# A change to a kernel

A Trainium2 kernel in Tile for eight cores. Each change is traced through the code before it is run; then its result is given, and at the end why.

## The inputs

From the reference program:

~~~python
D_MODEL = 1024
BATCH = 1
SEQ = 1024
DEPTH = 1
D_MIX = D_MODEL
D_CONV = D_MIX // 2
N_CONV_HEADS = 8
CONV_WIDTH = 31
D_POOL = D_MIX - D_CONV
POOL_WINDOWS = (2, 4, 8, 16)
N_POOL_GROUPS = len(POOL_WINDOWS)
POOL_GROUP_DIM = D_POOL // N_POOL_GROUPS
D_IN = 2 * D_CONV + D_POOL
D_FF = 2816
FFN_CONV_WIDTH = 3
EPS = 1e-6
kernel_name = "hybrid_conformer_pool_convffn_block"
_drawn_inputs = setup_float32
def setup_float32(seed: int = 0) -> dict:
    key = jax.random.key(0)
    ks = jax.random.split(key, 17)
    f32 = jnp.float32
    L = DEPTH
    def nrm(k, shape, scale):
        return jax.random.normal(k, shape, f32) * scale
    return {
        "x": jax.random.normal(ks[0], (BATCH, SEQ, D_MODEL), f32),
        "norm_mix_g": 1.0 + nrm(ks[1], (L, D_MODEL), 0.05),
        "w_in": nrm(ks[2], (L, D_MODEL, D_IN), D_MODEL ** -0.5),
        "conv_a_w": nrm(ks[3], (L, CONV_WIDTH, D_CONV), CONV_WIDTH ** -0.5),
        "conv_a_b": nrm(ks[4], (L, D_CONV), 0.02),
        "ln_a_g": 1.0 + nrm(ks[5], (L, D_CONV), 0.05),
        "ln_a_b": nrm(ks[6], (L, D_CONV), 0.02),
        "pool_w": nrm(ks[7], (L, N_POOL_GROUPS, POOL_GROUP_DIM, POOL_GROUP_DIM), POOL_GROUP_DIM ** -0.5),
        "pool_scale": 1.0 + nrm(ks[8], (L, D_POOL), 0.1),
        "w_out": nrm(ks[9], (L, D_MIX, D_MODEL), D_MIX ** -0.5),
        "norm_ffn_g": 1.0 + nrm(ks[10], (L, D_MODEL), 0.05),
        "w_up": nrm(ks[11], (L, D_MODEL, 2 * D_FF), D_MODEL ** -0.5),
        "conv_f_w": nrm(ks[12], (L, FFN_CONV_WIDTH, D_FF), FFN_CONV_WIDTH ** -0.5),
        "conv_f_b": nrm(ks[13], (L, D_FF), 0.02),
        "w_down": nrm(ks[14], (L, D_FF, D_MODEL), D_FF ** -0.5),
        "norm_final_g": 1.0 + nrm(ks[15], (D_MODEL,), 0.05),
    }
def setup_float32(seed=0):
    import zlib
    import numpy as np
    out = dict(_drawn_inputs(seed))
    spreads = {}
    factors = {'conv_a_b': 3.925, 'ln_a_b': 7.258, 'conv_f_b': 6.64}
    for name, (base, spread) in spreads.items():
        noise = np.random.default_rng([zlib.crc32(name.encode()), seed]).standard_normal(out[name].shape)
        drawn = base * np.exp(spread * noise) if base else spread * noise
        out[name] = __import__('jax').numpy.asarray(drawn.astype(out[name].dtype))
    for name, factor in factors.items():
        out[name] = (out[name] * factor).astype(out[name].dtype)
    return out
def setup_inputs():
    return {k: jnp.asarray(v).astype(jnp.bfloat16) for k, v in setup_float32(0).items()}
~~~

## The kernel

This version passes the check below. Lines that stand in the diff are not repeated here, as marked.

~~~python
import ml_dtypes
import numpy as np
from concourse import mybir, bass
from concourse.masks import make_identity
from concourse.replica_groups import get_cc_xor_peer_info
BF = mybir.dt.bfloat16
F32 = mybir.dt.float32
ACT = mybir.ActivationFunctionType
ALU = mybir.AluOpType
ET = mybir.EngineType
EPS = 1e-6
WINDOWS = (2, 4, 8, 16)
FFH = 1408
NT = 11
TABW = 2 * 288
def input_shard_spec():
    return {
        "w_down": (None, "core_a", None),
        "conv_f_w": (None, None, "core_a"),
        "conv_f_b": (None, "core_a"),
        "conv_a_w": (None, None, "hbm"),
        "conv_a_b": (None, "hbm"),
        "pool_w": (None, "hbm", None, None),
        "pool_scale": (None, "hbm"),
    }
def _table():
    t = np.zeros((8, 128, TABW), np.float32)
    for r in range(8):
        first = r < 2
        for gs in range(2):
            w = WINDOWS[2 * (r % 2) + gs]
            base = 288 * gs
            for o in range(-2, 256):
                if first and o < 0:
                    continue
                cnt = min(o + 1, w) if first else w
                for s in range(o - w + 1, o + 1):
                    if first and s < 0:
                        continue
                    v = 1.0 / cnt - (1.0 if s == o else 0.0)
                    if s < 0:
                        for j in range(4):
                            t[r, 32 * j + 32 + s, base + o + 2] = v
                    elif s < 128:
                        if o < 143:
                            t[r, s, base + 17 + o] = v
                    else:
                        t[r, s - 128, base + 160 + o - 128] = v
    return t.reshape(8 * 128, TABW).astype(ml_dtypes.bfloat16)
def _masks():
    t = np.ones((8, 128, 2), np.float32)
    t[0:2, :, 0] = 0.0
    t[0, :, 1] = 0.0
    return t.reshape(8 * 128, 2)
def kernel(tc, ins, outs):
    nc = tc.nc
    PE = nc.tensor
# ... lines 58 to 69 stand in the diff
        def peer(arm, x):
            p = get_cc_xor_peer_info(arm.logical, x, node_id_4=arm.node_id_4)
            return dict(pid=p.peer_pid, routing_id=p.peer_routing_id, dma_engine_mask=p.peer_dma_mask)
        def rows(nm):
# ... lines 74 to 79 stand in the diff
        vt1 = sb.tile([64, 128], BF, name="vt1")
        vt2 = sb.tile([62, 128], BF, name="vt2")
# ... lines 82 to 119 stand in the diff
        wv = sb.tile([128, 8, FFH], BF, name="wv")
        wd = sb.tile([128, NT, 1024], BF, name="wd", tag="wbig")
        wdd = ins["w_down"][0].rearrange("(k p) n -> p k n", p=128)
        gfin = sb.tile([128, 1024], BF, name="gfin")
# ... lines 124 to 148 stand in the diff
        V.memset(Wp[:], 0.0)
# ... lines 150 to 157 stand in the diff
        rbF = sb.tile([128, 2, 130], F32, name="rbF")
        precv = sb.tile([128, 2, 1024], BF, name="precv")
# ... lines 160 to 175 stand in the diff
                A.activation(Wp[32 * s:32 * s + 32, :, :, q0:8].rearrange("p j c q -> p j q c"),
# ... lines 177 to 303 stand in the diff
                V.tensor_copy(t[:, 0:2], pv[:, bass.ds(hv * 2 + c, 2)])
                V.tensor_copy(t[:, 2:4], pv[:, bass.ds(c + 2 - hv * 2, 2)])
            px = [bank(i, [128, 3, 130], F32, f"px{i}") for i in range(3)]
# ... lines 307 to 399 stand in the diff
            G.tensor_tensor(out=r2[:], in0=v2[:], in1=mhalf[:, 0:2], op=ALU.pow)
            dg2 = sb.tile([128, 130], F32, name="dg2")
            V.tensor_scalar(out=dg2[:, 2:130], in0=ident[:], scalar1=r2[:, 1:2], scalar2=None, op0=ALU.mult)
# ... lines 403 to 480 stand in the diff
~~~

## The check

Each version is built for the chip and then run in the instruction-level simulator with its race detector on. The run must end, and the outputs must be finite and agree with the reference within bounds. A version can fail by a data race, a semaphore race, a deadlock, NaN or inf, wrong values, a read of memory that it has not written, or a refusal by the build. The simulator fills memory that was never written with NaN and refuses most reads of bytes that still belong to an earlier tile. Tile gives a tile its slot at its first write; tiles of one tag take their slots in the order in which the code first writes them, while other ready work may be reordered; a deadlock over slots is found when the kernel is built.

## Change 1, to the kernel above

~~~diff
--- before.py
+++ after.py
@@ -58,12 +58,13 @@
     V = nc.vector
     A = nc.scalar
     G = nc.gpsimd
+    SP = nc.sync
     tab_d = nc.inline_tensor(_table(), name="postab")
     msk_d = nc.inline_tensor(_masks(), name="posmask")
     with (
         tc.tile_pool(name="sb", bufs=1) as sb,
         tc.tile_pool(name="ps", bufs=1, space=bass.MemoryType.PSUM) as ps,
-        tc.manual_schedule(engines={ET.PE}),
+        tc.manual_schedule(engines={ET.PE, ET.DVE, ET.Activation, ET.Pool, ET.SP}),
     ):
         def bank(i, shape, dt=F32, name=None):
             return ps.tile(shape, dt, tag=f"b{i}", name=name or f"bk{i}")
@@ -74,6 +75,12 @@
             return ins[nm][0].rearrange("(k p) -> k p", p=128)
         def after(dma, inst):
             tc.add_manual_dep(dma.ins, inst.ins.name, mybir.DependencyInfo(mybir.DependencyClass.Sync, mybir.DependencyReason.DATA), reason="load pacing")
+        def mm(out, lhsT, rhs, start, stop):
+            return PE.matmul(out, lhsT, rhs, start=start, stop=stop, skip_group_check=True)
+        def scaled(eng, out, in_, col):
+            if eng is A:
+                return A.activation(out, in_, ACT.Copy, scale=col)
+            return eng.tensor_scalar(out=out, in0=in_, scalar1=col, scalar2=None, op0=ALU.mult)
         ident = sb.tile([128, 128], BF, name="ident")
         make_identity(nc, ident[:])
         vt0 = sb.tile([8, 128], BF, name="vt0")
@@ -82,38 +89,38 @@
         A.dma_start(out=vt0[:], in_=rows("norm_mix_g"))
         A.dma_start(out=vt2[:], in_=ins["conv_a_w"][0].rearrange("k (c p) -> (k c) p", p=128))
         A.preload_act_table_set("silu_and_others")
-        for r0, nm, n in ((0, "norm_ffn_g", 8), (8, "conv_a_b", 2), (10, "pool_scale", 2), (12, "ln_a_g", 4), (16, "ln_a_b", 4), (20, "conv_f_b", 11)):
+        small = [(0, "norm_ffn_g", 8), (8, "conv_a_b", 2), (10, "pool_scale", 2), (12, "ln_a_g", 4), (16, "ln_a_b", 4), (20, "conv_f_b", 11)]
+        for r0, nm, n in small[:3]:
             G.dma_start(out=vt1[r0:r0 + n, :], in_=rows(nm))
-        G.dma_start(out=vt1[31:64, :], in_=ins["conv_f_w"][0].rearrange("k (c p) -> (k c) p", p=128))
-        pid = nc.sync.partition_id()
+        pid = SP.partition_id()
         xp = sb.tile([128, 2, 1024], BF, name="xp")
         xh = sb.tile([32, 1024], BF, name="xh")
-        nc.sync.dma_start(out=xp[:, 0, :], in_=ins["x"][0, bass.ds((pid // 2) * 256, 128), :])
-        nc.sync.dma_start(out=xp[:, 1, :], in_=ins["x"][0, bass.ds((pid // 2) * 256 + 128, 128), :])
-        nc.sync.dma_start(out=xh[:], in_=ins["x"][0, bass.ds((((pid // 2) + 3) % 4) * 256 + 224, 32), :])
+        SP.dma_start(out=xp[:, 0, :], in_=ins["x"][0, bass.ds((pid // 2) * 256, 128), :])
+        SP.dma_start(out=xp[:, 1, :], in_=ins["x"][0, bass.ds((pid // 2) * 256 + 128, 128), :])
+        SP.dma_start(out=xh[:], in_=ins["x"][0, bass.ds((((pid // 2) + 3) % 4) * 256 + 224, 32), :])
         tabm = sb.tile([128, 2], F32, name="tabm")
         w_in = sb.tile([128, 8, 3, 256], BF, name="w_in", tag="wbig")
         wi = ins["w_in"][0].rearrange("(k p) n -> p k n", p=128)
         hs = pid % 2
         for j, c in ((0, 512), (1, 0), (2, 1024)):
             for k in (0, 4):
-                nc.sync.dma_start(out=w_in[:, k:k + 4, j, :], in_=wi[:, k:k + 4, bass.ds(hs * 256 + c, 256)])
+                SP.dma_start(out=w_in[:, k:k + 4, j, :], in_=wi[:, k:k + 4, bass.ds(hs * 256 + c, 256)])
             if j == 0:
-                nc.sync.dma_start(out=tabm[:], in_=msk_d[bass.ds(pid * 128, 128), :])
+                SP.dma_start(out=tabm[:], in_=msk_d[bass.ds(pid * 128, 128), :])
         tab = sb.tile([128, TABW], BF, name="tab")
-        nc.sync.dma_start(out=tab[:], in_=tab_d[bass.ds(pid * 128, 128), :])
+        SP.dma_start(out=tab[:], in_=tab_d[bass.ds(pid * 128, 128), :])
         pw = sb.tile([128, 2, 128], BF, name="pw")
-        nc.sync.dma_start(out=pw[:], in_=ins["pool_w"][0].rearrange("g c d -> c g d"))
+        SP.dma_start(out=pw[:], in_=ins["pool_w"][0].rearrange("g c d -> c g d"))
+        xo = sb.tile([128, 1024], BF, name="xo")
+        xo2 = sb.tile([2, 1024], BF, name="xo2")
+        SP.dma_start(out=xo[:], in_=ins["x"][0, bass.ds(pid * 128, 128), :])
+        SP.dma_start(out=xo2[:], in_=ins["x"][0, bass.ds(((pid + 7) % 8) * 128 + 126, 2), :])
         w_out = sb.tile([128, 8, 1024], BF, name="w_out")
         wo = ins["w_out"][0].rearrange("(k p) n -> p k n", p=128)
-        nc.sync.dma_start(out=w_out[:, 4:6, :], in_=wo[:, bass.ds(hs * 2 + 4, 2), :])
-        nc.sync.dma_start(out=w_out[:, 6:8, :], in_=wo[:, bass.ds(6 - hs * 2, 2), :])
-        xo = sb.tile([128, 1024], BF, name="xo")
-        xo2 = sb.tile([2, 1024], BF, name="xo2")
-        nc.sync.dma_start(out=xo[:], in_=ins["x"][0, bass.ds(pid * 128, 128), :])
-        nc.sync.dma_start(out=xo2[:], in_=ins["x"][0, bass.ds(((pid + 7) % 8) * 128 + 126, 2), :])
-        nc.sync.dma_start(out=w_out[:, 0:2, :], in_=wo[:, bass.ds(hs * 2, 2), :])
-        nc.sync.dma_start(out=w_out[:, 2:4, :], in_=wo[:, bass.ds(2 - hs * 2, 2), :])
+        SP.dma_start(out=w_out[:, 4:6, :], in_=wo[:, bass.ds(hs * 2 + 4, 2), :])
+        SP.dma_start(out=w_out[:, 6:8, :], in_=wo[:, bass.ds(6 - hs * 2, 2), :])
+        SP.dma_start(out=w_out[:, 0:2, :], in_=wo[:, bass.ds(hs * 2, 2), :])
+        SP.dma_start(out=w_out[:, 2:4, :], in_=wo[:, bass.ds(2 - hs * 2, 2), :])
         half = pid // 4
         wu = ins["w_up"][0].rearrange("(k p) n -> p k n", p=128)
         wg = sb.tile([128, 8, FFH], BF, name="wg")
@@ -124,25 +131,22 @@
         def load_up(c0, cn, inst=None):
             s, n = c0 * 128, cn * 128
             for w, o in ((wg, 0), (wv, 2816)):
-                d = nc.sync.dma_start(out=w[:, :, s:s + n], in_=wu[:, :, bass.ds(half * FFH + (o + s), n)])
+                d = SP.dma_start(out=w[:, :, s:s + n], in_=wu[:, :, bass.ds(half * FFH + (o + s), n)])
                 if inst is not None:
                     after(d, inst)
         def load_down(c0, cn):
-            nc.sync.dma_start(out=wd[:, c0:c0 + cn, :], in_=wdd[:, c0:c0 + cn, :])
+            SP.dma_start(out=wd[:, c0:c0 + cn, :], in_=wdd[:, c0:c0 + cn, :])
         load_up(0, 2)
         hv = V.partition_id() % 2
         ha = A.partition_id() % 2
-        eye4 = sb.tile([128, 32], BF, name="eye4")
-        for s in range(4):
-            V.tensor_copy(eye4[32 * s:32 * s + 32, :], ident[32 * s:32 * s + 32, 32 * s:32 * s + 32])
+        wz = sb.tile([128, 512], BF, name="wz")
+        V.memset(wz[:], 0.0)
         o512 = sb.tile([128, 128], BF, name="o512")
         V.memset(o512[:], 1.0 / 512)
         o1024 = sb.tile([128, 1], BF, name="o1024")
         V.memset(o1024[:], 1.0 / 1024)
         onesf = sb.tile([128, 128], F32, name="onesf")
         V.memset(onesf[:], 1.0)
-        wz = sb.tile([128, 512], BF, name="wz")
-        V.memset(wz[:], 0.0)
         mhalf = sb.tile([128, 3], F32, name="mhalf")
         V.memset(mhalf[:], -0.5)
         Wp = sb.tile([128, 4, 2, 8], F32, name="Wp")
@@ -150,8 +154,10 @@
         R = sb.tile([128, 4, 2, 288], BF, name="R")
         for s in range(1, 4):
             V.memset(R[32 * s:32 * s + 32, :, :, 0:8 * s], 0.0)
+        eye4 = sb.tile([128, 32], BF, name="eye4")
+        for s in range(4):
+            V.tensor_copy(eye4[32 * s:32 * s + 32, :], ident[32 * s:32 * s + 32, 32 * s:32 * s + 32])
         x1z = sb.tile([128, 8, 2, 128], BF, name="x1z")
-        V.memset(x1z[:, :, :, 64:128], 0.0)
         yr = sb.tile([128, 4, 130], BF, name="yr")
         ysend = sb.tile([128, 4, 130], BF, name="ysend")
         h2 = sb.tile([128, 2, 8, 130], BF, name="h2")
@@ -160,16 +166,20 @@
         every = sb.tile([128, 4, 2, 1024], BF, name="every")
         psend = sb.tile([128, 2, 1024], BF, name="psend")
         ob = sb.tile([128, 2, 1024], BF, name="ob")
-        with tc.collective(replica_groups=[list(range(8))], shared_outs=[yr[:], h2[:], rbF[:], precv[:], every[:]], sems=10) as cc:
+        with tc.collective(replica_groups=[list(range(8))], shared_outs=[yr[:], h2[:], rbF[:], precv[:], every[:]], sems=11) as cc:
             def warm(b, n, name):
                 t = bank(b, [128, 512], F32, name)
                 for _ in range(n):
                     PE.matmul(t[:], wz[:, 0:128], wz[:], start=True, stop=True)
-            warm(7, 7, "warm0")
+            warm(7, 5, "warm0")
+            gmp = bank(4, [128, 8], BF, "gmp")
+            PE.transpose(gmp[:], vt0[:], ident[0:8, 0:8])
+            gm = sb.tile([128, 8], F32, name="gm")
+            V.tensor_copy(gm[:], gmp[:])
             wps = bank(3, [128, 4, 62], F32, "wps")
             for s in range(4):
                 for j in range(4):
-                    PE.matmul(wps[32 * s:32 * s + 32, j, :], vt2[:, 32 * j:32 * j + 32], ident[0:62, 0:62], start=(j == 0), stop=True, skip_group_check=True)
+                    mm(wps[32 * s:32 * s + 32, j, :], vt2[:, 32 * j:32 * j + 32], ident[0:62, 0:62], j == 0, True)
             for s in range(4):
                 q0 = 1 if s == 3 else 0
                 k0 = 23 - 8 * s + q0
@@ -177,127 +187,130 @@
                              wps[32 * s:32 * s + 32, :, 2 * k0:2 * (k0 + 8 - q0)].rearrange("p j (q c) -> p j q c", c=2), ACT.Copy, scale=0.5)
             S = sb.tile([128, 4, 16, 32], BF, name="S")
             for j in range(4):
-                G.tensor_tensor(
+                (V if j < 2 else G).tensor_tensor(
                     out=S[:, j, :, :], in0=eye4[:].unsqueeze(1).broadcast_to([128, 16, 32]),
                     in1=Wp[:, j, :, :].rearrange("p c q -> p (c q)").unsqueeze(2).broadcast_to([128, 16, 32]), op=ALU.mult)
-            gmp = bank(4, [128, 8], BF, "gmp")
-            PE.transpose(gmp[:], vt0[:], ident[0:8, 0:8])
-            gm = sb.tile([128, 8], F32, name="gm")
-            V.tensor_copy(gm[:], gmp[:])
+            warm(7, 2, "warm1")
             pt = [bank(i, [128, 3, 288], BF, f"pt{i}") for i in range(3)]
             for c0, cn, src in ((32, 128, xp[:, 0, :]), (160, 128, xp[:, 1, :]), (0, 32, xh[:])):
                 for k in range(8):
                     PE.transpose(pt[k // 3][:, k % 3, c0:c0 + cn], src[:, k * 128:k * 128 + 128], ident[0:cn, 0:cn])
-            pv = sb.tile([128, 64], F32, name="pv")
-            gf = pv[:, 0:8]
-            cab, psc = pv[:, 8:10], pv[:, 10:12]
-            cfb, cfw = pv[:, 20:31], pv[:, 31:64]
-            hT = sb.tile([128, 8, 288], BF, name="hT")
-            for k in range(8):
-                if k % 2:
-                    A.activation(hT[:, k, :], pt[k // 3][:, k % 3, :], ACT.Copy, scale=gm[:, k:k + 1])
-                else:
-                    V.tensor_scalar(out=hT[:, k, :], in0=pt[k // 3][:, k % 3, :], scalar1=gm[:, k:k + 1], scalar2=None, op0=ALU.mult)
+            warm(7, 3, "warm2")
             junk = sb.tile([128, 1024], BF, name="junk")
             junk2 = sb.tile([128, 1024], BF, name="junk2")
             ss = sb.tile([128, 3], F32, name="ss")
-            A.activation(junk[:], xp[:, 0, :], ACT.Square, accum_out=ss[:, 0:1])
-            V.scalar_tensor_tensor(out=junk2[:], in0=xp[:, 1, :], scalar=1.0, in1=xp[:, 1, :], op0=ALU.mult, op1=ALU.mult, accum_out=ss[:, 1:2])
-            A.activation(junk[0:32, :], xh[:], ACT.Square, accum_out=ss[0:32, 2:3])
+            A.activation(junk[:], xp[:, 0, :], ACT.Square, scale=1.0 / 32, accum_out=ss[:, 0:1])
+            V.scalar_tensor_tensor(out=junk2[:], in0=xp[:, 1, :], scalar=1.0 / 1024, in1=xp[:, 1, :], op0=ALU.mult, op1=ALU.mult, accum_out=ss[:, 1:2])
+            A.activation(junk[0:32, :], xh[:], ACT.Square, scale=1.0 / 32, accum_out=ss[0:32, 2:3])
             for j in range(1, 4):
-                V.tensor_copy(ss[32 * j:32 * j + 32, 2:3], ss[0:32, 2:3])
+                G.tensor_copy(ss[32 * j:32 * j + 32, 2:3], ss[0:32, 2:3])
             ms = sb.tile([128, 3], F32, name="ms")
-            V.tensor_scalar(out=ms[:], in0=ss[:], scalar1=1.0 / 1024, scalar2=EPS, op0=ALU.mult, op1=ALU.add)
+            G.tensor_scalar(out=ms[:], in0=ss[:], scalar1=EPS, scalar2=None, op0=ALU.add)
             rs = sb.tile([128, 3], F32, name="rs")
             G.tensor_tensor(out=rs[:], in0=ms[:], in1=mhalf[:], op=ALU.pow)
+            for r0, nm, n in small[3:]:
+                G.dma_start(out=vt1[r0:r0 + n, :], in_=rows(nm))
+            G.dma_start(out=vt1[31:64, :], in_=ins["conv_f_w"][0].rearrange("k (c p) -> (k c) p", p=128))
+            G.memset(x1z[:, :, :, 64:128], 0.0)
+            hT = sb.tile([128, 8, 288], BF, name="hT")
+            for k in range(8):
+                scaled(A if k % 2 else V, hT[:, k, :], pt[k // 3][:, k % 3, :], gm[:, k:k + 1])
             dgx = sb.tile([128, 288], F32, name="dgx")
             V.tensor_scalar(out=dgx[:, 32:160], in0=ident[:], scalar1=rs[:, 0:1], scalar2=None, op0=ALU.mult)
             V.tensor_scalar(out=dgx[:, 160:288], in0=ident[:], scalar1=rs[:, 1:2], scalar2=None, op0=ALU.mult)
             V.tensor_scalar(out=dgx[0:32, 0:32], in0=ident[0:32, 0:32], scalar1=rs[0:32, 2:3], scalar2=tabm[0:32, 0:1], op0=ALU.mult, op1=ALU.mult)
-            pg = [bank(4 + m, [128, 288], F32, f"ig{m}") for m in range(2)]
-            pl = [bank(6 + m, [128, 288], F32, f"iv{m}") for m in range(2)]
+            ig = [bank(4 + m, [128, 288], F32, f"ig{m}") for m in range(2)]
+            iv = [bank(6 + m, [128, 288], F32, f"iv{m}") for m in range(2)]
             for k in range(8):
                 for m in range(2):
-                    PE.matmul(pg[m][:], w_in[:, k, 0, m * 128:m * 128 + 128], hT[:, k, :], start=(k == 0), stop=(k == 7))
-            pvp = bank(2, [128, 64], BF, "pvp")
-            PE.transpose(pvp[:], vt1[:], ident[0:64, 0:64])
-            V.tensor_copy(pv[:], pvp[:])
+                    mm(ig[m][:], w_in[:, k, 0, m * 128:m * 128 + 128], hT[:, k, :], k == 0, k == 7)
             rb = bank(3, [128, 288], F32, "rb")
-            PE.matmul(rb[:, 32:288], onesf[:], dgx[:, 32:288], start=True, stop=False, skip_group_check=True)
-            PE.matmul(rb[:, 0:32], onesf[0:32, :], dgx[0:32, 0:32], start=False, stop=True, skip_group_check=True)
+            mm(rb[:, 32:288], onesf[:], dgx[:, 32:288], True, False)
+            mm(rb[:, 0:32], onesf[0:32, :], dgx[0:32, 0:32], False, True)
             rbs = sb.tile([128, 288], F32, name="rbs")
             A.copy(rbs[:], rb[:])
             for m in range(2):
                 for k in range(8):
-                    PE.matmul(pl[m][:], w_in[:, k, 1, m * 128:m * 128 + 128], hT[:, k, :], start=(k == 0), stop=(k == 7))
+                    mm(iv[m][:], w_in[:, k, 1, m * 128:m * 128 + 128], hT[:, k, :], k == 0, k == 7)
+            pvp = bank(2, [128, 64], BF, "pvp")
+            PE.transpose(pvp[:], vt1[:], ident[0:64, 0:64])
             hh = sb.tile([128, 2, 288], BF, name="hh")
             gn = sb.tile([128, 2, 288], F32, name="gn")
             vr = sb.tile([128, 2, 288], F32, name="vr")
             for m in range(2):
-                V.tensor_tensor(out=gn[:, m, :], in0=pg[m][:], in1=rbs[:], op=ALU.mult)
+                V.tensor_tensor(out=gn[:, m, :], in0=ig[m][:], in1=rbs[:], op=ALU.mult)
                 A.activation(gn[:, m, :], gn[:, m, :], ACT.Tanh, scale=0.5)
-            for m in range(2):
-                V.tensor_tensor(out=vr[:, m, :], in0=pl[m][:], in1=rbs[:], op=ALU.mult)
+            def glu(m):
+                V.tensor_tensor(out=vr[:, m, :], in0=iv[m][:], in1=rbs[:], op=ALU.mult)
                 V.scalar_tensor_tensor(out=hh[:, m, :], in0=gn[:, m, :], scalar=1.0, in1=vr[:, m, :], op0=ALU.add, op1=ALU.mult)
+            def spread(m, who):
                 for s in range(4):
                     for j in range(4):
                         o = R[32 * s:32 * s + 32, j, m, 8 * s:288]
                         i = hh[32 * j:32 * j + 32, m, 0:288 - 8 * s]
-                        e = "VAVGVAVVVAVGVAVG"[s * 4 + j]
-                        if e == "G":
-                            G.tensor_copy(o, i)
-                        elif e == "A":
+                        e = who[s * 4 + j]
+                        if e == "A":
                             A.copy(o, i)
                         else:
-                            V.tensor_copy(o, i)
-            pn = bank(0, [128, 2, 256], F32, "pn")
-            pnh = bank(1, [128, 256], F32, "pnh")
+                            (G if e == "G" else V).tensor_copy(o, i)
+            pn = [bank(0, [128, 256], F32, "pn0"), bank(1, [128, 256], F32, "pn1"), bank(4, [128, 256], F32, "pn2")]
+            xn = sb.tile([128, 3, 256], BF, name="xn")
+            glu(0)
+            spread(0, "VAVGVAVVVAVGVAVG")
             for b in range(2):
                 for k in range(8):
-                    PE.matmul(pn[:, b, :], hT[:, k, 32 + 128 * b:160 + 128 * b], w_in[:, k, 2, :], start=(b == 0 and k == 0), stop=(k == 7), skip_group_check=True)
+                    mm(pn[b][:], hT[:, k, 32 + 128 * b:160 + 128 * b], w_in[:, k, 2, :], k == 0, k == 7)
+                if b == 0:
+                    scaled(A, xn[:, 0, :], pn[0][:], rs[:, 0:1])
             for kk in range(2):
                 for j in range(4):
-                    PE.matmul(pnh[32 * j:32 * j + 32, :], hT[:, 4 * kk + j, 0:32], w_in[:, 4 * kk + j, 2, :], start=(kk == 0), stop=(kk == 1), skip_group_check=True)
-            xn = sb.tile([128, 3, 256], BF, name="xn")
-            for b in range(2):
-                A.activation(xn[:, b, :], pn[:, b, :], ACT.Copy, scale=rs[:, b:b + 1])
-            A.activation(xn[:, 2, :], pnh[:], ACT.Copy, scale=rs[:, 2:3])
-            pc = [bank(4 + i, [128, 258], F32, f"pc{i}") for i in range(2)]
+                    mm(pn[2][32 * j:32 * j + 32, :], hT[:, 4 * kk + j, 0:32], w_in[:, 4 * kk + j, 2, :], kk == 0, kk == 1)
+            glu(1)
+            spread(1, "VAVGVGVVVAVGVVVG")
+            pv = sb.tile([128, 64], F32, name="pv")
+            V.tensor_copy(pv[:], pvp[:])
+            gf = pv[:, 0:8]
+            cab, psc = pv[:, 8:10], pv[:, 10:12]
+            cfb, cfw = pv[:, 20:31], pv[:, 31:64]
+            scaled(A, xn[:, 1, :], pn[1][:], rs[:, 1:2])
+            scaled(A, xn[:, 2, :], pn[2][:], rs[:, 2:3])
+            pc = [bank(6 + i, [128, 258], F32, f"pc{i}") for i in range(2)]
             pb = [bank(2 + i, [128, 258], F32, f"pb{i}") for i in range(2)]
-            pm = [bank(6 + i, [128, 258], F32, f"pm{i}") for i in range(2)]
+            pm = [bank(4 + i, [128, 258], F32, f"pm{i}") for i in range(2)]
             dT = sb.tile([128, 2, 258], BF, name="dT")
             yo = sb.tile([128, 4, 130], BF, name="yo")
-            ct = 0
-            for ct in range(2):
+            def conv(ct):
                 for q in range(8):
                     for j in range(4):
-                        PE.matmul(pc[ct][32 * j:32 * j + 32, :], S[:, j, ct * 8 + q, :], R[:, j, ct, 23 + q:281 + q],
-                                  start=(q == 0), stop=(q == 7), skip_group_check=True)
-                if ct == 0:
-                    for g in range(2):
-                        b0 = 288 * g
-                        gc = slice(g * 128, g * 128 + 128)
-                        PE.matmul(pb[g][:, 0:17], xn[:, 2, gc], tab[:, b0:b0 + 17], start=True, stop=False, skip_group_check=True)
-                        PE.matmul(pb[g][:, 2:145], xn[:, 0, gc], tab[:, b0 + 17:b0 + 160], start=False, stop=False, skip_group_check=True)
-                        PE.matmul(pb[g][:, 130:258], xn[:, 1, gc], tab[:, b0 + 160:b0 + 288], start=False, stop=True, skip_group_check=True)
-                    V.tensor_copy(dT[:, 0, :], pb[0][:])
-                    A.copy(dT[:, 1, :], pb[1][:])
+                        mm(pc[ct][32 * j:32 * j + 32, :], S[:, j, ct * 8 + q, :], R[:, j, ct, 23 + q:281 + q], q == 0, q == 7)
+            conv(0)
             for g in range(2):
-                PE.matmul(pm[g][:], pw[:, g, :], dT[:, g, :], start=True, stop=True)
-            def windows(eng_v, reg, dst, src, ownp):
-                off = reg * 128 if ownp else 128 - reg * 128
-                return dst, src[:, bass.ds(off, 130)]
+                b0 = 288 * g
+                gc = slice(g * 128, g * 128 + 128)
+                mm(pb[g][:, 0:17], xn[:, 2, gc], tab[:, b0:b0 + 17], True, False)
+                mm(pb[g][:, 2:145], xn[:, 0, gc], tab[:, b0 + 17:b0 + 160], False, False)
+                mm(pb[g][:, 130:258], xn[:, 1, gc], tab[:, b0 + 160:b0 + 288], False, True)
             V.tensor_scalar(out=ysend[:, 0, :], in0=pc[0][:, bass.ds(128 - hv * 128, 130)], scalar1=cab[:, 0:1], scalar2=None, op0=ALU.add)
+            A.copy(dT[:, 0, :], pb[0][:])
+            V.tensor_copy(dT[:, 1, :], pb[1][:])
+            conv(1)
+            for g in range(2):
+                mm(pm[g][:], pw[:, g, :], dT[:, g, :], True, True)
             A.activation(ysend[:, 1, :], pc[1][:, bass.ds(128 - ha * 128, 130)], ACT.Identity, bias=cab[:, 1:2])
-            V.tensor_scalar(out=ysend[:, 2, :], in0=pm[0][:, bass.ds(128 - hv * 128, 130)], scalar1=psc[:, 0:1], scalar2=None, op0=ALU.mult)
-            A.activation(ysend[:, 3, :], pm[1][:, bass.ds(128 - ha * 128, 130)], ACT.Copy, scale=psc[:, 1:2])
             for arm in tc.SwitchCoreId([ET.Pool], n=128):
                 cc.remote_dma(yr[:, 0:2, :], ysend[:, 0:2, :], remote_sem=cc.sems[0], **peer(arm, 1))
+            cc.wait_inc(cc.sems[0], 16, acquire=[yr[:, 0:2, :]])
+            scaled(V, ysend[:, 2, :], pm[0][:, bass.ds(128 - hv * 128, 130)], psc[:, 0:1])
+            scaled(A, ysend[:, 3, :], pm[1][:, bass.ds(128 - ha * 128, 130)], psc[:, 1:2])
+            for arm in tc.SwitchCoreId([ET.Pool], n=128):
                 cc.remote_dma(yr[:, 2:4, :], ysend[:, 2:4, :], remote_sem=cc.sems[1], **peer(arm, 1))
+            cc.wait_inc(cc.sems[1], 16, acquire=[yr[:, 2:4, :]])
             V.tensor_scalar(out=yo[:, 0, :], in0=pc[0][:, bass.ds(hv * 128, 130)], scalar1=cab[:, 0:1], scalar2=None, op0=ALU.add)
             A.activation(yo[:, 1, :], pc[1][:, bass.ds(ha * 128, 130)], ACT.Identity, bias=cab[:, 1:2])
-            V.tensor_scalar(out=yo[:, 2, :], in0=pm[0][:, bass.ds(hv * 128, 130)], scalar1=psc[:, 0:1], scalar2=None, op0=ALU.mult)
-            A.activation(yo[:, 3, :], pm[1][:, bass.ds(ha * 128, 130)], ACT.Copy, scale=psc[:, 1:2])
+            scaled(V, yo[:, 2, :], pm[0][:, bass.ds(hv * 128, 130)], psc[:, 0:1])
+            scaled(A, yo[:, 3, :], pm[1][:, bass.ds(ha * 128, 130)], psc[:, 1:2])
+            yq = sb.tile([128, 4, 130], BF, name="yq")
+            A.activation(yq[:, 0:2, :], yo[:, 0:2, :], ACT.Square)
             lng = sb.tile([128, 4], F32, name="lng")
             lnb = sb.tile([128, 4], F32, name="lnb")
             for t, c in ((lng, 12), (lnb, 16)):
@@ -307,93 +320,82 @@
             def pxs(m):
                 return px[m // 3][:, m % 3, :]
             for m in range(8):
-                PE.matmul(pxs(m)[:, 2:130], xo[:, m * 128:m * 128 + 128], ident[:], start=(m % 3 == 0), stop=False, skip_group_check=True)
+                mm(pxs(m)[:, 2:130], xo[:, m * 128:m * 128 + 128], ident[:], m % 3 == 0, False)
             for m in range(8):
-                PE.matmul(pxs(m)[:, 0:2], xo2[:, m * 128:m * 128 + 128], ident[0:2, 0:2], start=False, stop=False, skip_group_check=True)
-            yq = sb.tile([128, 4, 130], BF, name="yq")
+                mm(pxs(m)[:, 0:2], xo2[:, m * 128:m * 128 + 128], ident[0:2, 0:2], False, False)
+            def proj(k, src, stop=False):
+                for m in range(8):
+                    mm(pxs(m), w_out[:, k, m * 128:m * 128 + 128], src, False, stop)
             st = bank(3, [128, 4], F32, "st")
             mb = bank(7, [128, 130], F32, "mb")
-            sem = cc.sems[0]
-            A.activation(yq[:, 0:2, :], yo[:, 0:2, :], ACT.Square)
-            cc.wait_inc(cc.sems[0], 16, acquire=[yr[:, 0:2, :]])
-            cc.wait_inc(cc.sems[1], 16, acquire=[yr[:, 2:4, :]])
-            got = A.activation(yq[:, 2:4, :], yr[:, 0:2, :], ACT.Square)
-            load_up(2, 2, got)
             def yc(c):
                 return yo[:, c, :] if c < 2 else yr[:, c - 2, :]
-            first = True
-            for cts in ((0, 1), (2, 3)):
-                for c in cts:
-                    PE.matmul(mb[:], o512[:], yc(c), start=(c == 0), stop=(c == 3))
+            def stats(cts, first):
                 for b, c0 in ((0, 0), (1, 2)):
                     for i in range(2):
                         for c in cts:
                             t = yq[:, c, :] if i else yc(c)
-                            PE.matmul(st[:, 2 * i + b:2 * i + b + 1], t[:, c0:c0 + 128], o512[:, 0:1], start=first, stop=(c == 3), skip_group_check=True)
+                            mm(st[:, 2 * i + b:2 * i + b + 1], t[:, c0:c0 + 128], o512[:, 0:1], first, c == 3)
                             first = False
-                if cts[0] == 0:
-                    for k in (4, 5):
-                        for m in range(8):
-                            PE.matmul(pxs(m), w_out[:, k, m * 128:m * 128 + 128], yo[:, k - 2, :], start=False, stop=False, skip_group_check=True)
+                for c in cts:
+                    mm(mb[:], o512[:], yc(c), c == 0, c == 3)
+            stats((0, 1), True)
+            proj(4, yo[:, 2, :])
+            proj(5, yo[:, 3, :])
+            got = A.activation(yq[:, 2:4, :], yr[:, 0:2, :], ACT.Square)
+            load_up(2, 3, got)
+            stats((2, 3), False)
             mu2 = sb.tile([128, 2], F32, name="mu2")
             A.activation(mu2[:], st[:, 0:2], ACT.Square)
+            mbs = sb.tile([128, 130], F32, name="mbs")
+            A.copy(mbs[:], mb[:])
             ve = sb.tile([128, 2], F32, name="ve")
             V.scalar_tensor_tensor(out=ve[:], in0=st[:, 2:4], scalar=EPS, in1=mu2[:], op0=ALU.add, op1=ALU.subtract)
             rl = sb.tile([128, 2], F32, name="rl")
             G.tensor_tensor(out=rl[:], in0=ve[:], in1=mhalf[:, 0:2], op=ALU.pow)
-            mbs = sb.tile([128, 130], F32, name="mbs")
-            A.copy(mbs[:], mb[:])
             z = sb.tile([128, 4, 130], F32, name="z")
             for c in range(4):
                 V.tensor_tensor(out=z[:, c, :], in0=yc(c), in1=mbs[:], op=ALU.subtract)
+            proj(6, yr[:, 2, :])
+            proj(7, yr[:, 3, :])
             dg = sb.tile([128, 130], F32, name="dg")
             V.tensor_scalar(out=dg[:, 2:130], in0=ident[:], scalar1=rl[:, 1:2], scalar2=None, op0=ALU.mult)
             V.tensor_scalar(out=dg[:, 0:2], in0=ident[:, 0:2], scalar1=rl[:, 0:1], scalar2=None, op0=ALU.mult)
-            for k in (6, 7):
-                for m in range(8):
-                    PE.matmul(pxs(m), w_out[:, k, m * 128:m * 128 + 128], yr[:, k - 4, :], start=False, stop=False, skip_group_check=True)
             lb = bank(4, [128, 130], F32, "lb")
-            PE.matmul(lb[:], onesf[:], dg[:], start=True, stop=True)
+            mm(lb[:], onesf[:], dg[:], True, True)
+            warm(6, 3, "warm3")
             ym = sb.tile([128, 4, 130], BF, name="ym")
             for c in range(4):
                 V.tensor_tensor(out=z[:, c, :], in0=z[:, c, :], in1=lb[:], op=ALU.mult)
                 A.activation(ym[:, c, :], z[:, c, :], ACT.Silu, bias=lnb[:, c:c + 1], scale=lng[:, c:c + 1])
-            sq = sb.tile([128, 8, 130], BF, name="sq")
-            for k in range(3):
-                for m in range(8):
-                    PE.matmul(pxs(m), w_out[:, k, m * 128:m * 128 + 128], ym[:, k, :], start=False, stop=False, skip_group_check=True)
+            for c in range(4):
+                proj(c, ym[:, c, :], c == 3)
             for m in range(8):
-                PE.matmul(pxs(m), w_out[:, 3, m * 128:m * 128 + 128], ym[:, 3, :], start=False, stop=True, skip_group_check=True)
-            for m in range(8):
-                if m % 2:
-                    A.activation(h2[:, 0, m, :], pxs(m), ACT.Copy, scale=gf[:, m:m + 1])
-                else:
-                    V.tensor_scalar(out=h2[:, 0, m, :], in0=pxs(m), scalar1=gf[:, m:m + 1], scalar2=None, op0=ALU.mult)
+                scaled(A if m % 2 else V, h2[:, 0, m, :], pxs(m), gf[:, m:m + 1])
             for arm in tc.SwitchCoreId([ET.Pool], n=128):
                 cc.remote_dma(h2[:, 1, :, :], h2[:, 0, :, :], remote_sem=cc.sems[2], **peer(arm, 4))
             cc.wait_inc(cc.sems[2], 8, acquire=[h2[:, 1, :, :]])
+            sq = sb.tile([128, 8, 130], BF, name="sq")
             for i in range(3):
                 n = min(3, 8 - 3 * i)
                 A.activation(sq[:, 3 * i:3 * i + n, :], px[i][:, 0:n, :], ACT.Square)
             aT = sb.tile([128, NT, 2, 2, 64], BF, name="aT")
+            pgs, pls = {}, {}
             def up(i, o):
-                last = None
                 for k in range(8):
-                    last = PE.matmul(pgs[i][:, o, :], wg[:, k, i * 128:i * 128 + 128], h2[:, o, k, :], start=(k == 0 and o.start == 0), stop=(k == 7), skip_group_check=True)
+                    mm(pgs[i][:, o, :], wg[:, k, i * 128:i * 128 + 128], h2[:, o, k, :], k == 0 and o.start == 0, k == 7)
                 for k in range(8):
-                    PE.matmul(pls[i][:, o, :], wv[:, k, i * 128:i * 128 + 128], h2[:, o, k, 2:130], start=(k == 0 and o.start == 0), stop=(k == 7), skip_group_check=True)
-                return last
-            pgs, pls = {}, {}
-            for i in range(2):
-                pgs[i] = bank(4 + i, [128, 2, 130], F32, f"pg{i}")
-                pls[i] = bank(6 + i, [128, 2, 128], F32, f"pl{i}")
+                    mm(pls[i][:, o, :], wv[:, k, i * 128:i * 128 + 128], h2[:, o, k, 2:130], k == 0 and o.start == 0, k == 7)
+            def up_banks(i):
+                pgs[i] = bank(4 + i % 2, [128, 2, 130], F32, f"pg{i}")
+                pls[i] = bank(6 + i % 2, [128, 2, 128], F32, f"pl{i}")
+            up_banks(0)
+            up_banks(1)
             up(0, slice(0, 1))
             st2 = bank(3, [128, 2], F32, "st2")
-            first = True
             for m in range(8):
                 for b, c0 in ((0, 0), (1, 2)):
-                    PE.matmul(st2[:, b:b + 1], sq[:, m, c0:c0 + 128], o1024[:], start=first, stop=(m == 7), skip_group_check=True)
-                    first = False
+                    mm(st2[:, b:b + 1], sq[:, m, c0:c0 + 128], o1024[:], m == 0 and b == 0, m == 7)
             v2 = sb.tile([128, 2], F32, name="v2")
             V.tensor_scalar(out=v2[:], in0=st2[:], scalar1=EPS, scalar2=None, op0=ALU.add)
             r2 = sb.tile([128, 2], F32, name="r2")
@@ -403,78 +405,110 @@
             V.tensor_scalar(out=dg2[:, 0:2], in0=ident[:, 0:2], scalar1=r2[:, 0:1], scalar2=tabm[:, 1:2], op0=ALU.mult, op1=ALU.mult)
             up(1, slice(0, 1))
             rb2 = bank(3, [128, 130], F32, "rb2")
-            PE.matmul(rb2[:], onesf[:], dg2[:], start=True, stop=True)
+            mm(rb2[:], onesf[:], dg2[:], True, True)
             A.copy(rbF[:, 0, :], rb2[:])
             for arm in tc.SwitchCoreId([ET.Pool], n=128):
-                cc.remote_dma(rbF[:, 1, :], rbF[:, 0, :], remote_sem=cc.sems[9], **peer(arm, 4))
-            cc.wait_inc(cc.sems[9], 8, acquire=[rbF[:, 1, :]])
+                cc.remote_dma(rbF[:, 1, :], rbF[:, 0, :], remote_sem=cc.sems[3], **peer(arm, 4))
+            cc.wait_inc(cc.sems[3], 8, acquire=[rbF[:, 1, :]])
             for i in range(3):
                 n = min(3, 8 - 3 * i)
                 for b in range(2):
                     A.copy(x1z[:, 3 * i:3 * i + n, b, 0:64], px[i][:, 0:n, 2 + 64 * b:66 + 64 * b])
-            for i in range(NT):
-                if i < 2:
-                    here = up(i, slice(1, 2))
-                    if i == 0:
-                        load_up(4, 2, here)
-                        load_up(6, 2)
-                        load_up(8, 3)
-                        load_down(0, 4)
-                        load_down(4, 4)
-                        load_down(8, 3)
-                        nc.sync.dma_start(out=gfin[:], in_=ins["norm_final_g"][:].partition_broadcast(128))
-                else:
-                    pgs[i] = bank(4 + i % 2, [128, 2, 130], F32, f"pg{i}")
-                    pls[i] = bank(6 + i % 2, [128, 2, 128], F32, f"pl{i}")
-                    up(i, slice(0, 2))
-                pg, pl = pgs[i], pls[i]
+            sgr = {}
+            def gate(i):
+                pv_ = pgs[i]
                 gs = sb.tile([128, 2, 130], F32, name=f"gs_{i}", tag="gs", bufs=2)
                 t0 = sb.tile([128, 2, 128], F32, name=f"t0_{i}", tag="t0", bufs=2)
                 t1 = sb.tile([128, 2, 128], F32, name=f"t1_{i}", tag="t1", bufs=2)
                 sg = sb.tile([128, 2, 128], F32, name=f"sg_{i}", tag="sg", bufs=2)
-                V.tensor_tensor(out=gs[:], in0=pg[:], in1=rbF[:], op=ALU.mult)
+                sr = sgr[i] = sb.tile([128, 2, 128], F32, name=f"sr_{i}", tag="sr", bufs=2)
+                g = V.tensor_tensor(out=gs[:], in0=pv_[:], in1=rbF[:], op=ALU.mult)
                 A.activation(t0[:], gs[:, :, 0:128], ACT.Copy, scale=cfw[:, i:i + 1])
+                if i:
+                    finish(i - 1)
                 V.scalar_tensor_tensor(out=t1[:], in0=gs[:, :, 1:129], scalar=cfw[:, 11 + i:12 + i], in1=t0[:], op0=ALU.mult, op1=ALU.add)
                 V.scalar_tensor_tensor(out=t0[:], in0=gs[:, :, 2:130], scalar=cfw[:, 22 + i:23 + i], in1=t1[:], op0=ALU.mult, op1=ALU.add)
                 A.activation(sg[:], t0[:], ACT.Silu, bias=cfb[:, i:i + 1])
-                G.tensor_tensor(out=t1[:], in0=sg[:], in1=rbF[:, :, 2:130], op=ALU.mult)
-                V.tensor_tensor(out=aT[:, i, :, :, :].rearrange("p b o t -> p o b t"), in0=t1[:].rearrange("p o (b t) -> p o b t", b=2),
-                                in1=pl[:].rearrange("p o (b t) -> p o b t", b=2), op=ALU.mult)
+                G.tensor_tensor(out=sr[:], in0=sg[:], in1=rbF[:, :, 2:130], op=ALU.mult)
+                return g
+            def finish(i):
+                V.tensor_tensor(out=aT[:, i, :, :, :].rearrange("p b o t -> p o b t"), in0=sgr[i][:].rearrange("p o (b t) -> p o b t", b=2),
+                                in1=pls[i][:].rearrange("p o (b t) -> p o b t", b=2), op=ALU.mult)
+            for i in range(NT):
+                if i < 2:
+                    up(i, slice(1, 2))
+                else:
+                    up_banks(i)
+                    up(i, slice(0, 2))
+                g = gate(i)
+                if i == 0:
+                    load_up(5, 1, g)
+                    load_up(6, 2)
+                    load_up(8, 3)
+                    load_down(0, 4)
+                    load_down(4, 4)
+                    load_down(8, 3)
+                    SP.dma_start(out=gfin[:], in_=ins["norm_final_g"][:].partition_broadcast(128))
             ov = outs[0][0].rearrange("(h r b t) d -> b r h t d", h=2, r=4, b=2)
-            for b in range(2):
-                pd = [bank(2 * b + hf, [128, 512], F32, f"pd{b}{hf}") for hf in range(2)]
-                fin = sb.tile([128, 1024], F32, name=f"fin{b}")
-                fg = sb.tile([128, 1024], F32, name=f"fg{b}", tag="fg")
-                fs = sb.tile([128, 2], F32, name=f"fs{b}")
-                for hf in range(2):
-                    c = slice(hf * 512, hf * 512 + 512)
-                    for m in range(4):
-                        PE.matmul(pd[hf][:, m * 128:m * 128 + 128], x1z[:, 4 * hf + m, b, :], ident[:], start=(m == 0), stop=False, skip_group_check=True)
-                    for k in range(NT):
-                        PE.matmul(pd[hf][:], aT[:, k, b, :, :], wd[:, k, c], start=False, stop=(k == NT - 1), skip_group_check=True)
-                    A.copy(psend[:, b, hf * 512:hf * 512 + 256], pd[hf][:, 0:256])
-                    V.tensor_copy(psend[:, b, hf * 512 + 256:hf * 512 + 512], pd[hf][:, 256:512])
-                    sem = cc.sems[3 + 2 * b + hf]
-                    for arm in tc.SwitchCoreId([ET.Pool], n=128):
-                        cc.remote_dma(precv[64:128, b, c], psend[0:64, b, c], remote_sem=sem, **peer(arm, 4))
-                        cc.remote_dma(precv[0:64, b, c], psend[64:128, b, c], remote_sem=sem, **peer(arm, 4))
-                    cc.wait_inc(sem, 16, acquire=[precv[:, b, c]])
-                    V.tensor_tensor(out=fin[:, c], in0=pd[hf][:], in1=precv[:, b, c], op=ALU.add)
-                    A.activation(junk[:, c], fin[:, c], ACT.Square, accum_out=fs[:, hf:hf + 1])
-                    V.tensor_tensor(out=fg[:, c], in0=fin[:, c], in1=gfin[:, c], op=ALU.mult)
-                fv = sb.tile([128, 1], F32, name=f"fv{b}")
-                V.tensor_tensor(out=fv[:], in0=fs[:, 0:1], in1=fs[:, 1:2], op=ALU.add)
-                V.tensor_scalar(out=fv[:], in0=fv[:], scalar1=1.0 / 1024, scalar2=EPS, op0=ALU.mult, op1=ALU.add)
-                fr = sb.tile([128, 1], F32, name=f"fr{b}")
-                G.tensor_tensor(out=fr[:], in0=fv[:], in1=mhalf[:, 0:1], op=ALU.pow)
-                A.activation(ob[:, b, 0:448], fg[:, 0:448], ACT.Copy, scale=fr[:])
-                V.tensor_scalar(out=ob[:, b, 448:1024], in0=fg[:, 448:1024], scalar1=fr[:], scalar2=None, op0=ALU.mult)
+            pieces = [(0, 0, 512), (0, 512, 512), (1, 0, 512), (1, 512, 256), (1, 768, 256)]
+            pd = {}
+            fin = [sb.tile([128, 1024], F32, name=f"fin{b}") for b in range(2)]
+            fs = sb.tile([128, 5], F32, name="fs")
+            fv = [sb.tile([128, 1], F32, name=f"fv{b}") for b in range(2)]
+            fr = [sb.tile([128, 1], F32, name=f"fr{b}") for b in range(2)]
+            def down(n):
+                b, c, w = pieces[n]
+                pd[n] = bank((0, 1, 2, 3, 4)[n], [128, w], F32, f"pd{n}")
+                for m in range(w // 128):
+                    mm(pd[n][:, m * 128:m * 128 + 128], x1z[:, c // 128 + m, b, :], ident[:], m == 0, False)
+                for k in range(NT):
+                    mm(pd[n][:], aT[:, k, b, :, :], wd[:, k, c:c + w], False, k == NT - 1)
+            def send(n):
+                b, c, w = pieces[n]
+                h = w // 2
+                A.copy(psend[:, b, c:c + h], pd[n][:, 0:h])
+                V.tensor_copy(psend[:, b, c + h:c + w], pd[n][:, h:w])
+                for arm in tc.SwitchCoreId([ET.Pool], n=128):
+                    cc.remote_dma(precv[64:128, b, c:c + w], psend[0:64, b, c:c + w], remote_sem=cc.sems[4 + n], **peer(arm, 4))
+                    cc.remote_dma(precv[0:64, b, c:c + w], psend[64:128, b, c:c + w], remote_sem=cc.sems[4 + n], **peer(arm, 4))
+                cc.wait_inc(cc.sems[4 + n], 16, acquire=[precv[:, b, c:c + w]])
+            def add(n):
+                b, c, w = pieces[n]
+                cs = slice(c, c + w)
+                V.tensor_tensor(out=fin[b][:, cs], in0=pd[n][:], in1=precv[:, b, cs], op=ALU.add)
+                A.activation(junk[:, cs], fin[b][:, cs], ACT.Square, scale=1.0 / 32, accum_out=fs[:, n:n + 1])
+                V.tensor_tensor(out=fin[b][:, cs], in0=fin[b][:, cs], in1=gfin[:, cs], op=ALU.mult)
+            def close(b):
+                G.tensor_tensor(out=fr[b][:], in0=fv[b][:], in1=mhalf[:, 0:1], op=ALU.pow)
+                A.activation(ob[:, b, 0:448], fin[b][:, 0:448], ACT.Copy, scale=fr[b][:])
+                V.tensor_scalar(out=ob[:, b, 448:1024], in0=fin[b][:, 448:1024], scalar1=fr[b][:], scalar2=None, op0=ALU.mult)
                 for arm in tc.SwitchCoreId([ET.Pool, ET.SP], n=128):
                     r = arm.logical % 8
                     if r in (1, 2, 3):
-                        cc.remote_dma(every[:, r, b, :], ob[:, b, :], remote_sem=cc.sems[7 + b], **peer(arm, r))
+                        cc.remote_dma(every[:, r, b, :], ob[:, b, :], remote_sem=cc.sems[9 + b], **peer(arm, r))
                     elif r == 0:
-                        nc.sync.dma_start(out=ov[b, 0], in_=ob[:, b, :])
-                        cc.wait_inc(cc.sems[7 + b], 48, acquire=[every[:, :, b, :]])
+                        SP.dma_start(out=ov[b, 0], in_=ob[:, b, :])
+                        cc.wait_inc(cc.sems[9 + b], 48, acquire=[every[:, :, b, :]])
                         for q in range(1, 4):
-                            nc.sync.dma_start(out=ov[b, q], in_=every[:, q, b, :])
+                            SP.dma_start(out=ov[b, q], in_=every[:, q, b, :])
+            finish(NT - 1)
+            down(0)
+            send(0)
+            down(1)
+            send(1)
+            add(0)
+            down(2)
+            add(1)
+            V.scalar_tensor_tensor(out=fv[0][:], in0=fs[:, 0:1], scalar=EPS, in1=fs[:, 1:2], op0=ALU.add, op1=ALU.add)
+            close(0)
+            send(2)
+            down(3)
+            send(3)
+            add(2)
+            down(4)
+            send(4)
+            add(3)
+            V.scalar_tensor_tensor(out=fs[:, 2:3], in0=fs[:, 2:3], scalar=EPS, in1=fs[:, 3:4], op0=ALU.add, op1=ALU.add)
+            add(4)
+            V.tensor_tensor(out=fv[1][:], in0=fs[:, 2:3], in1=fs[:, 4:5], op=ALU.add)
+            close(1)
~~~

### Trace

1. Diff, hunk by hunk.
 - `manual_schedule` widens from PE to PE, DVE, Activation, Pool and SP; `SP` alias.
 - Helpers `mm` and `scaled`.
 - Loads: the Pool loads of `vt1` are split into `small[:3]` and `small[3:]`; `xo`, `xo2` move ahead of `w_out`.
 - Setup: `wz` and `eye4` move; the `x1z` zeros move to Pool.
 - `sems` goes 10 to 11; `gmp` goes first; extra `warm` calls use b7 and b6; two S products go to V.
 - Norm: 1/1024 is folded into the squares; `ss` copies and `ms` go to Pool.
 - `pn` becomes three tiles on b0, b1, b4; `pc` moves to b6/b7 and `pm` to b4/b5.
 - `yr` waits move up behind each send; `stats`, `proj`, `up_banks`, `gate`, `finish` appear; `sr` is a new tag with two slots.
 - Load split becomes (2,3), (5,1). The tail becomes five pieces, `pd` on b0..b4, sems 4..10.

2. With all five engines in code order, can a queue block on something later in the code? For ordinary data each wait names an earlier instruction. The exception is a slot whose old tile has a reader or a writer that stands after the new tile's first write. So each one-slot tag needs a walk in code order.

3. Banks 0 to 2. b0: `pt0` (last read by `hT`), `pn0` (read by `scaled(A, xn[:, 0, :]`), `px0` (last read by the `x1z` copies), `pd0`. b1 has the same shape: `pt1`, `pn1`, `px1`, `pd1`, with `pn1` read before `px`. b2: `pt2`, `pvp`, `pb0`, `px2`, `pd2`. The late reader is `V.tensor_copy(pv[:], pvp[:])`, which stands after `spread(1, ...)` but before the first `pb[0]` matmul, which follows `conv(0)`. No later reader.

4. Bank 3: `wps` (read into `Wp`), `rb` (read by `A.copy(rbs`), `pb1` (read by `V.tensor_copy(dT[:, 1, :]`), `st` (read by `mu2` and `ve`), `st2` (read by `v2`), `rb2` (read into `rbF`), `pd3`. Bank 4: `gmp`, `ig0` (read by the `gn` loop), `pn2` (read into `xn[:, 2, :]` before `pm` is written), `pm0` (last read by `yo[:, 2, :]`), `lb` (read by the `z` loop), then even `pg`, then `pd4`. `pg10` sits on 4 + 10%2 = 4 and is read in `gate(10)`, before `down(4)`. Both chains are ordered.

5. Banks 5 to 7. b5: `ig1`, `pm1`, odd `pg`. b6: `iv0` read in `glu(0)`, `pc0` last read by `yo[:, 0, :]`, `warm3`, even `pl`. b7: warms, `iv1` read in `glu(1)`, `pc1` last read by `yo[:, 1, :]`, `mb` read by `A.copy(mbs`, odd `pl`. `conv(0)` follows `glu(1)`, so `pc` never precedes a reader of `iv`.

6. Does delaying `finish` close a cycle in the FFN loop? i=0: `gate(0)` reads `pg0`, no finish. i=1: `gate(1)` calls `finish(0)`, freeing `pl0`. i=2: `up_banks(2)` wants b4 (`pg0`, read in `gate(0)`) and b6 (`pl0`, read in `gate(1)`); both earlier. i=6 wants `pg4` and `pl4`, freed in `gate(4)` and `gate(5)`. i=10 wants `pl8`, freed in `gate(9)`; `finish(10)` follows the loop and precedes `down(0)`. `sr` has two slots: `sr_2` is written after `finish(0)` has read `sr_0`. No cycle.

7. SBUF tag `wbig`: `w_in`'s last reader is the `pn` block; `wd`'s first write is `load_down(0, 4)` at i=0. On the in-order SP queue, `load_up(2, 3, got)` waits for an A instruction above it and `load_up(5, 1, g)` for the V product of `gate(0)`. Neither producer needs chunks 2 and up: `up(0)` and `up(1)` use chunks 0 and 1. Coverage 0-1, 2-4, 5, 6-7, 8-10 gives 11. Closed.

8. Cross-core waits: each core sends `ysend[:, 0:2]` then waits `sems[0]` at 16; its partner (XOR 1) does the same, and the send precedes the wait on both. The same holds for sems 1, 2 and 3 and for each `send(n)`. Semaphores: 0,1,2,3, 4+n up to 8, 9+b up to 10: eleven, matching `sems=11`, each with one wait and one source phase.

9. Does core 0 in `close(0)` hang, waiting 48 before its `send(2)`? Cores 1, 2, 3 reach their `close(0)` after pieces 0 and 1, which need cores 5, 6, 7 only through `send(1)`. Partners of 1, 2, 3 under XOR 4 are 5, 6, 7, and none of them waits for core 0's piece 2 to send those pieces. Core 4 merely waits longer. The three senders add 3 × 16 = 48, the constant already waited for. Closed.

10. Accumulation flags. The Trainium skill's PSUM page says `first_mm` clears the bits of the whole bank in the quadrants written. `pn0` and `pn1` are now alone in their banks, with start at k=0. `pn2` starts once per quadrant at kk=0. `st` has start only on the first matmul: `first = False` inside `stats`, and the second call passes False. `st2` starts at m=0, b=0. `px` keeps one start per bank. For `up(0, slice(1, 2))`, start is false and its columns' bits were cleared by the first half, so the first write overwrites; `st2` and `rb2` lie in b3, so they leave b4..b7 alone.

11. Down pieces: piece 3 has c=512, w=256, so `x1z` indices 4 and 5; piece 4 has c=768, indices 6 and 7; piece 1 gives 4..7. `wd[:, k, c:c + w]` matches. `fv[0]` = fs0 + EPS + fs1; for b=1, fs2 + EPS + fs3 and then + fs4. Square with scale 1/32 gives x²/1024, and EPS enters once. In `add`, the in-place multiply by `gfin` overwrites what Square reads; that is an ordinary write-after-read on tracked tile accesses.

12. Input norm: Square at scale 1/32 and V with scalar 1/1024 both yield mean terms; `ms` adds only EPS. The `ss[32j..]` copies on Pool move across partitions, and `ms` on Pool then reads them. The Trainium skill's GPSIMD page warns that consecutive Pool instructions do not order the cores, so a semaphore is needed; the order here rests on tracked tile dependencies, for which `manual_schedule` fixes only the order of issue. The operands are all SBUF, legal for Pool. This is the most exposed new access, with `ms` naming all of `ss`.

13. New or moved reads. `wz` is memset before `warm0`. `eye4` is written before S. `vt1` rows 0-7, 8-9, 10-11, 12-15, 16-19, 20-30, 31-63 are all loaded ahead of the `pvp` transpose. `gf`, `cab`, `psc` are used after the `pv` copy; `lng` and `lnb` too. `yq[:, 0:2]` is written before `stats((0, 1), True)`, `yq[:, 2:4]` before the second. `proj(6)` and `proj(7)` read `yr[:, 2]` and `yr[:, 3]`, acquired by the sems[1] wait. Both `spread` strings hold 16 letters, so every R block is written; the `x1z` zeros come from `G.memset` and columns 0:64 from A.

14. Legality and space: `scaled` is called with A or V only, and Pool touches no PSUM. S on V takes two partition-0 inputs. SBUF gains 2 × 1024 bytes for `sr` and loses `fg`'s 4096, so space shrinks.

15. Weighing: slot chains, cross-core waits, flags and arithmetic all close. The riskiest new access is the Pool read of `ss` just copied by Pool, closed by `G.tensor_scalar(out=ms[:], in0=ss[:], ...)` naming those bytes as a tracked dependency. The remaining doubt is how the scheduler treats collective waits when all engines are fixed. The forecast is a pass.

Verdict before the run: it passes the check (chance of passing: 86 in 100).

### Result

The version passed the check.

## Why change 1 passed

A near version read memory that it had not written, or went out of bounds:

~~~text
concourse.bass_interp.WorkerFailure: Worker process crashed during simulation: 1 (exit code 1), 2 (exit code 1), 3 (exit code 1), 5 (exit code 1), 6 (exit code 1), 7 (exit code 1)
Worker 1 raised RuntimeError: Attempt to read data for sbuf tensor aT_1047 (id: 68) accessed memory that's uninitialized
(The other workers' errors are in this exception's `raised`, and on stderr.)
~~~

From that version to this one:

~~~diff
--- before.py
+++ after.py
@@ -492,6 +492,6 @@
                         for q in range(1, 4):
                             SP.dma_start(out=ov[b, q], in_=every[:, q, b, :])
+            finish(NT - 1)
             down(0)
-            finish(NT - 1)
             send(0)
             down(1)
~~~

The place where this could most easily break is the delayed gate product. Trip i of the loop no longer writes `aT[:, i]`; from i = 1 on `gate(i)` calls `finish(i - 1)`, so after the loop chunks 0 to 9 are written and chunk 10 is not. `down(0)` reads all eleven chunks in `for k in range(NT)`, through `aT[:, k, b, :, :]`. The line `finish(NT - 1)`, placed before `down(0)`, writes chunk 10 in time.

The near version has the same two calls in the other order. A dependency is taken from accesses already traced, so there the matmul of k = 10 had no earlier writer of `aT[:, 10]` to wait for. The later `finish` became a write after that read instead. The message fits: a read of tensor `aT_1047` "accessed memory that's uninitialized". It names the tensor but not the instruction; the last matmul of `down(0)` is the likely reader, as chunk 10 is the only chunk still unwritten there.

The rule, that code order decides whether a read waits for a write, comes from the language's tracing of read-after-write dependencies; the message shows its consequence.

On a chip. No chip run of this version is shown, and a pass in the simulator leaves that open.

The trace in hindsight. The forecast was right. Step 6 holds the order that matters: "`finish(10)` follows the loop and precedes `down(0)`". It used that order for bank slots and did not state that `down(0)` reads chunk 10 of `aT`; step 13, the list of moved reads, omits `aT`.

Step 9 is false in "waiting 48 before its `send(2)`": `cc.wait_inc` by default executes nothing and holds no engine; later accesses of `every[:, :, b, :]` wait, here the SP stores. Its "Core 4 merely waits longer" falls with it, since core 0's `send(2)` goes out on Pool, which that wait does not hold. Step 8 shares the error in "then waits `sems[0]` at 16".

Step 12 is not false, but its choice of riskiest access is not the one that the near version tests. The result settles step 15's doubt about collective waits under the wider schedule for the simulator only. Banks, semaphore counts and load coverage recount correctly.

To carry over. When a loop's product is delayed by one trip, find the call that produces the last trip's chunk and check that it stands in the code before the first reader of all chunks.
